# A change to a kernel

A Trainium2 kernel in raw Bass. Each change is traced through the code before it is run; then its result is given, and at the end why.

## The inputs

From the reference program:

~~~python
D_MODEL = 1024
BATCH = 1
SEQ = 1024
DEPTH = 1
MLA_HEADS = 8
Q_LORA_RANK = 256
KV_LORA_RANK = 128
QK_NOPE_DIM = 64
QK_ROPE_DIM = 32
V_HEAD_DIM = 64
ROPE_THETA = 10000.0
Q_BLOCK = 128
SSM_GROUP = 16
SSM_GROUPS = 32
SSM_WIDTH = SSM_GROUP * SSM_GROUPS
SSM_STATE = 64
DT_MIN = 0.001
DT_MAX = 0.1
D_FF = 2816
FFN_RES = 0.5
EPS = 1e-6
N_BRANCH = 2
MAX_POS_OFFSET = 4096
OFF_CQ = 0
OFF_CKV = OFF_CQ + Q_LORA_RANK
OFF_KR = OFF_CKV + KV_LORA_RANK
OFF_U = OFF_KR + QK_ROPE_DIM
OFF_GA = OFF_U + SSM_WIDTH
OFF_GS = OFF_GA + D_MODEL
IN_PROJ = OFF_GS + D_MODEL
kernel_name = "hybrid_mla_s5_macaron_encoder"
~~~

The reference program's inputs, by name, type and shape:

~~~text
x: float32 [1, 1024, 1024]
positions: int32 [1, 1024]
ffn1_norm: float32 [1, 1024]
ffn1_w_gate: float32 [1, 1024, 2816]
ffn1_w_up: float32 [1, 1024, 2816]
ffn1_w_down: float32 [1, 2816, 1024]
mix_norm: float32 [1, 1024]
w_in: float32 [1, 1024, 2976]
q_norm: float32 [1, 256]
w_uq: float32 [1, 256, 768]
kv_norm: float32 [1, 128]
w_ukv: float32 [1, 128, 1024]
w_o_attn: float32 [1, 512, 1024]
ssm_lambda_re: float32 [1, 2, 32, 64]
ssm_lambda_im: float32 [1, 2, 32, 64]
ssm_log_dt: float32 [1, 2, 32]
ssm_b_re: float32 [1, 2, 32, 64, 16]
ssm_b_im: float32 [1, 2, 32, 64, 16]
ssm_c_re: float32 [1, 2, 32, 16, 64]
ssm_c_im: float32 [1, 2, 32, 16, 64]
ssm_d: float32 [1, 512]
w_glu: float32 [1, 512, 1024]
b_glu: float32 [1, 1024]
w_o_ssm: float32 [1, 512, 1024]
w_out: float32 [1, 1024, 1024]
ffn2_norm: float32 [1, 1024]
ffn2_w_gate: float32 [1, 1024, 2816]
ffn2_w_up: float32 [1, 1024, 2816]
ffn2_w_down: float32 [1, 2816, 1024]
final_norm: float32 [1024]
~~~

## The kernel

This version passes the check below. Parts that the changes do not touch are left out, as marked.

~~~python
import math
from contextlib import ExitStack
import numpy as np
import concourse.bass as bass
from concourse import mybir
F32 = mybir.dt.float32
F32R = mybir.dt.float32r
I32 = mybir.dt.int32
ALU = mybir.AluOpType
ACT = mybir.ActivationFunctionType
AX = mybir.AxisListType
def two_pi_parts():
# ... lines 13 to 18 left out
P = 128
# ... lines 20 to 22 left out
ST = SEQ // P
# ... lines 24 to 42 left out
def semaphores(nc, ctx, tag):
    def sem(name):
        ctx.taken.append(nc.alloc_semaphore(f"{tag}_{name}"))
# ... lines 46 to 73 left out
class ColumnProduct:
    def __init__(self, nc, ctx, tag, w, tiles, rhs_hi, rhs_lo, psum, slot0=0, room=None, S=2):
        sb = lambda n, s, d=F32: ctx.enter_context(nc.sbuf_tensor(f"{tag}_{n}", s, d))
        sem = semaphores(nc, ctx, tag)
        self.K, self.S = w.shape[0] // P, S
        self.w, self.tiles, self.N = w.rearrange("(k p) f -> p k f", p=P), tiles, len(tiles)
# ... lines 80 to 91 left out
    def load(self, sp, n):
        if n >= self.N:
            return
        if n >= self.S:
            sp.wait_ge(self.lo_done, n - self.S + 1)
        sp.dma_start(self.raw[n % self.S][:], self.w[:, :, self.tiles[n]:self.tiles[n] + P]).then_inc(self.raw_in[n % self.S], 16)
    def high(self, act, n):
        if n >= self.N:
            return
        act.wait_ge(self.raw_in[n % self.S], 16 * (n // self.S + 1))
        if n >= self.S:
            act.wait_ge(self.mm_done, n - self.S + 1)
        act.copy(self.hi[:, n % self.S], self.raw[n % self.S][:]).then_inc(self.hi_done, 1)
    def low(self, dve, n):
        if n >= self.N:
            return
        dve.wait_ge(self.hi_done, n + 1)
        if n >= self.S:
            dve.wait_ge(self.mm_done, n - self.S + 1)
        dve.tensor_tensor(self.lo[:, n % self.S], self.raw[n % self.S][:], self.hi[:, n % self.S].bitcast(F32), ALU.subtract).then_inc(self.lo_done, 1)
    def product(self, pe, n, ready=None):
        pe.wait_ge(self.lo_done, n + 1)
        if n >= 2:
            pe.wait_ge(self.read[n % 2], n // 2)
        for k in range(self.K):
            if ready:
                ready(k)
            for half in range(2):
                sl = slice(half * HALF, (half + 1) * HALF)
                mm = three_passes(pe, self.ps[n % 2][:, half, :], self.hi[:, n % self.S, k, :], self.lo[:, n % self.S, k, :],
                                  self.rhs_hi[:, k, sl], self.rhs_lo[:, k, sl], k == 0, k == self.K - 1)
        mm.then_inc(self.mm_done, 1)
class RowProduct:
    def __init__(self, nc, ctx, tag, jobs, lhs, psum):
        sb = lambda n, s, d=F32: ctx.enter_context(nc.sbuf_tensor(f"{tag}_{n}", s, d))
        sem = semaphores(nc, ctx, tag)
        self.jobs, self.lhs, self.psum = jobs, lhs, psum
# ... lines 129 to 135 left out
    def load(self, sp, n):
        units = self.units()
        w, parts, width = self.jobs[units[n][0]]
        k = units[n][1]
        if n >= 2:
            sp.wait_ge(self.lo_done, n - 1)
        for at, cols in parts:
            sp.dma_start(self.raw[n % 2][:, at:at + cols.stop - cols.start], w[k * P:(k + 1) * P, cols]).then_inc(self.raw_in[n % 2], 16)
# ... lines 144 to 146 left out
    def high(self, act, n):
        units = self.units()
        if n >= len(units):
            return
        width = self.jobs[units[n][0]][2]
        act.wait_ge(self.raw_in[n % 2], self.arrived(n))
        if n >= 2:
            act.wait_ge(self.k_done, n - 1)
        act.copy(self.hi[:, n % 2, 0:width], self.raw[n % 2][:, 0:width]).then_inc(self.hi_done, 1)
    def low(self, eng, n):
        units = self.units()
        if n >= len(units):
            return
        width = self.jobs[units[n][0]][2]
        eng.wait_ge(self.hi_done, n + 1)
        if n >= 2:
            eng.wait_ge(self.k_done, n - 1)
        eng.tensor_tensor(self.lo[:, n % 2, 0:width], self.raw[n % 2][:, 0:width], self.hi[:, n % 2, 0:width].bitcast(F32), ALU.subtract).then_inc(self.lo_done, 1)
    def products(self, pe, ready=None):
        units = self.units()
        for n, (j, k) in enumerate(units):
# ... lines 168 to 172 left out
            for m in range(ST):
# ... lines 174 to 176 left out
                mm = three_passes(pe, self.psum[:, m, 0:width], hi, lo, self.hi[:, n % 2, 0:width], self.lo[:, n % 2, 0:width], k == 0, last)
# ... lines 178 to 186 left out
class Norm:
    def __init__(self, nc, ctx, tag, gain, rows, ident, nT_hi, nT_lo, psum, dump):
        sb = lambda n, s, d=F32: ctx.enter_context(nc.sbuf_tensor(f"{tag}_{n}", s, d))
        sem = semaphores(nc, ctx, tag)
        self.gain, self.rows, self.ident = gain, rows, ident
        self.hi, self.lo, self.psum, self.dump = nT_hi, nT_lo, psum, dump
# ... lines 193 to 196 left out
        self.s_xn, self.s_tr, self.s_hi, self.s_lo = map(sem, ("xn", "tr", "nhi", "nlo"))
    def load(self, sp):
        sp.dma_start(self.gb[:], self.gain.rearrange("(a d) -> a d", a=1).broadcast_to([P, D])).then_inc(self.s_gain, 16)
# ... lines 200 to 273 left out
GROUPS, STATE, SG = 32, 64, 16
T = P // SG
CH = SEQ // T
WIDTH = GROUPS * SG
SLOTS = 2 * T - 1
QR, KVR, NOPE, ROPE, VH, HEADS = 256, 128, 64, 32, 64, 8
# ... lines 280 to 286 left out
class Tables:
    CHUNK_AT, CHUNKS, PAIR = 35, 16, 2
    def __init__(self, nc, ctx, w, psum, ident, ring_at, tail_at, E_dram, C_dram, kern_dram, lam8_dram):
# ... lines 290 to 293 left out
        ctx.enter_context(nc.sbuf_tensor("tb_own", [P, 3 * KB // 4], F32))
# ... lines 295 to 350 left out
    def tensor(self, pe):
# ... lines 352 to 354 left out
        for c in range(2):
            mm = pe.transpose(self.turned_lam[:, c], self.lam_raw[:, c, :], self.ident[0:GROUPS, 0:GROUPS])
        mm.then_inc(s["tr_lam"], 1)
        for c in range(2):
# ... lines 359 to 362 left out
            for b in range(4):
                mm = pe.transpose(self.turned_c[:, b * P:(b + 1) * P], self.c_raw[:, c, b, :], self.ident[:])
            mm.then_inc(s["tr_c"], 1)
        for ch in range(self.CHUNKS):
# ... lines 367 to 370 left out
            for c in range(2):
                for g in range(self.PAIR):
                    mm = pe.transpose(self.turned_x[:, c, g, :], self.X[:, c, g].rearrange("p t i -> p (t i)"), self.ident[:])
# ... lines 374 to 379 left out
            for i in range(self.PAIR):
# ... lines 381 to 383 left out
                for c in range(2):
                    mm = pe.matmul(self.kern_out[0:SG, i, P:P + SG], self.Bb[:, c, g, :], self.C0[:, c, g, :], start=c == 0, stop=c == 1)
# ... lines 386 to 417 left out
    def vector(self, dve):
# ... lines 419 to 421 left out
        add = lambda o, a, b: link(dve.tensor_tensor(o, a, b, ALU.add))
# ... lines 423 to 548 left out
QUAD = ST // 2
KH = KT // 2
# ... lines 551 to 558 left out
def ffn_phase(nc, tag, gain, w_gate, w_up, w_down, rows, ident, psum, hidden, residual, x=None, finish=None, tables=None, ahead=0, following=None):
    with Phase(nc) as ctx:
        sb = lambda n, s, d=F32: ctx.enter_context(nc.sbuf_tensor(f"{tag}_{n}", s, d))
# ... lines 562 to 574 left out
        S = at("S", [P, 4, KH, P], F32, "S")
# ... lines 576 to 604 left out
        s_sum, s_hi, s_lo, s_mm = map(sem, ("sum", "hi", "lo", "mm"))
# ... lines 606 to 635 left out
        def _(sp):
            def load_matrix(n):
                p, j = n // 2, n % 2
                for t in range(2):
                    at = (p + t * PAIRS) * P
                    sp.dma_start(raw[j][:, :, t * P:(t + 1) * P], weights[j][:, :, at:at + P]).then_inc(s_raw[j], 16)
# ... lines 642 to 650 left out
                sp.dma_start(h_raw[v % 8][:], hidden[(k,) + STORED[q]]).then_inc(s_hraw[v % 8], 16)
            def take(m):
                if m < ahead:
                    return
                if x is not None:
# ... lines 656 to 671 stand in the diff
            if tb:
                tb.sync(sp)
            for p in range(PAIRS):
                for j in range(2):
                    n = 2 * p + j
                    if n + 2 < MATS:
                        sp.wait_ge(s_lo, place(n, PRODUCTS - 1) + 1)
                        load_matrix(n + 2)
# ... lines 680 to 685 left out
            sp.wait_ge(s_lo, PRODUCTS * MATS)
# ... lines 687 to 706 left out
            for v in range(12, UNITS):
                if v == 2 * PAIRS:
                    for m in range(ST):
                        sp.dma_start(rows[:, m, :], residual[m * P:(m + 1) * P, :]).then_inc(s_res, 16)
                    if closing:
                        sp.dma_start(fgain[:], closing[0].rearrange("(a d) -> a d", a=1).broadcast_to([P, D])).then_inc(s_fgain, 16)
# ... lines 713 to 725 left out
        def _(act):
            def square(m):
                if x is not None:
                    act.wait_ge(s_x[m], 16)
                if m > ahead:
                    act.wait_ge(s_sq, m - ahead)
                act.activation(dump[:], rows[:, m, :], ACT.Square, accum_out=stat[:, 0, m:m + 1]).then_inc(s_sq, 1)
            def squares(i):
                square(2 * i)
                square(2 * i + 1)
                norm.root(act, i - ahead // 2, slice(2 * i, 2 * i + 2))
# ... lines 737 to 740 left out
            def sums_high(m):
                if m == 0:
                    act.wait_ge(s_sq, ST - ahead)
# ... lines 744 to 749 left out
            def high(n, q):
                j = n % 2
                src = (raw[j][:, 0:4, 0:P], S[:, 1], raw[j][:, 4:8, 0:P], S[:, 2], S[:, 0], raw[j][:, 4:8, P:], S[:, 3])[q]
                summed = (0, 2, 0, 3, 1, 0, 4)[q]
                if n:
                    act.wait_ge(s_mm, place(n - 1, q) + 1)
                elif q >= 3:
                    act.wait_ge(s_tr, ALL_TURNED)
                if summed:
                    act.wait_ge(s_sum, 4 * n + summed)
                else:
                    act.wait_ge(s_raw[j], 32 * (n // 2 + 1))
                act.copy(A_hi[:, q], src).then_inc(s_hi, 1)
# ... lines 763 to 786 left out
            def unit_high(v):
# ... lines 788 to 790 left out
                elif v == 0:
                    act.wait_ge(s_lo, PRODUCTS * MATS)
# ... lines 793 to 856 left out
        def low_half(eng, n, q):
# ... lines 858 to 860 left out
            eng.tensor_tensor(A_lo[:, q], src, A_hi[:, q].bitcast(F32), ALU.subtract).then_inc(s_lo, 1)
        @block.vector
        def _(dve):
            def rstd(i):
                norm.inverse(dve, i - ahead // 2, slice(2 * i, 2 * i + 2))
            def variance(i):
                dve.wait_ge(s_sq, 2 * i + 2 - ahead)
                norm.var(dve, i - ahead // 2, slice(2 * i, 2 * i + 2))
            def scaled(m):
                if m == ahead:
                    dve.wait_ge(s_gain, 16)
                if x is None:
                    dve.wait_ge(s_kept[m], 16)
                dve.scalar_tensor_tensor(out=rows[:, m, :], in0=rows[:, m, :], scalar=stat[:, 3, m:m + 1],
                                         in1=gb[:], op0=ALU.mult, op1=ALU.mult).then_inc(s_xn, 1)
            def normalised(i):
                variance(i)
                rstd(i)
                scaled(2 * i)
                scaled(2 * i + 1)
# ... lines 881 to 888 left out
            def low(n, q):
                low_half(dve, n, q)
# ... lines 891 to 898 left out
            def pair_sum(p, i):
# ... lines 900 to 903 left out
                out, a, b, op = ((g[:, 1], h[:, 3], h[:, 1], ALU.add), (g[:, 2], g[:, 1], h[:, 0], ALU.subtract),
                                 (g[:, 3], h[:, 0], h[:, 3], ALU.subtract), (h[:, 3], h[:, 2], g[:, 2], ALU.subtract))[i]
                dve.tensor_tensor(out, a, b, op).then_inc(s_hs, 1)
            tables_on = beside(dve, "dve")
            if not ahead:
                normalised(0)
# ... lines 910 to 916 stand in the diff
            if not ahead:
# ... lines 918 to 923 stand in the diff
            low(1, 2)
            sums_low(1)
            sums_low(2)
            sums_low(3)
            for q in (1, 3, 4, 5, 6):
                low(0, q)
            def matrix(n):
# ... lines 931 to 933 left out
                for q in range(PRODUCTS):
                    dve.wait_ge(s_mm, place(n, q) + 1)
                    if q == 1:
                        dve.wait_ge(s_t1, n + 1)
                        dve.tensor_tensor(t2, bank(b), t1_of(n), ALU.add).then_inc(s_t2, 1)
# ... lines 939 to 943 left out
                    if q == 3:
                        dve.tensor_tensor(t3, bank(b), t1_of(n), ALU.add).then_inc(s_t3, 1)
                    if q == 4:
# ... lines 947 to 949 left out
                        dve.tensor_tensor(dst[:, 1], bank(c), t3, ALU.add).then_inc(s_c22, 1)
                    if q == 5:
                        dve.tensor_tensor(dst[:, 2], bank(b), t3, ALU.add).then_inc(s_c21, 1)
                    if q == 6:
                        dve.wait_ge(s_t2, n + 1)
                        dve.tensor_tensor(dst[:, 3], bank(c), t2, ALU.add).then_inc(s_c12, 1)
                    if n + 1 < MATS:
                        if n or q not in LOW_BLOCKS:
                            low(n + 1, q)
# ... lines 959 to 974 left out
            def into(out, src, done, round_, i):
                if round_:
                    dve.wait_ge(done, (round_ - 1) * QUAD + i + 1)
                dve.scalar_tensor_tensor(out=out, in0=src, scalar=0.5, in1=out, op0=ALU.mult, op1=ALU.add).then_inc(done, 1)
            low_left, low_right = (lambda i: rows[:, i, left]), (lambda i: rows[:, i, right])
            high_left, high_right = (lambda i: rows[:, QUAD + i, left]), (lambda i: rows[:, QUAD + i, right])
            def evict(q, i):
                tile_done(dve, q, i)
                bank_ = unit_bank(q, i)
                if q == 3:
                    dve.wait_ge(s_u1, i + 1)
                    dve.tensor_tensor(u1[:, i, :], bank_, u1[:, i, :], ALU.add).then_inc(s_v, 1)
# ... lines 987 to 1000 left out
            def spread(i):
                dve.wait_ge(s_v, i + 1)
                dve.wait_ge(s_u5, i + 1)
                dve.tensor_tensor(u5[:, i, :], u1[:, i, :], u5[:, i, :], ALU.add).then_inc(s_w, 1)
# ... lines 1005 to 1077 left out
        def _(pool):
            def combine(i):
# ... lines 1080 to 1083 left out
                pool.wait_ge(s_xn, QUAD + i + 1 - ahead)
# ... lines 1085 to 1090 left out
            def sums(n, part=slice(0, 4)):
# ... lines 1092 to 1094 left out
                for i, (a, b, op, q) in list(enumerate(((A21, A22, ALU.add, 4), (S[:, 0], A11, ALU.subtract, 1),
                                                   (A11, A21, ALU.subtract, 3), (A12, S[:, 1], ALU.subtract, 6))))[part]:
                    if n:
                        pool.wait_ge(s_lo, place(n - 1, q) + 1)
# ... lines 1099 to 1109 left out
        def _(pe):
# ... lines 1111 to 1136 left out
            def product(out, q, first, last):
                for k in range(KH):
                    mm = three_passes(pe, out, A_hi[:, q, k, :], A_lo[:, q, k, :], B_hi[:, q, k, :], B_lo[:, q, k, :], first and k == 0, last and k == KH - 1, not first)
                mm.then_inc(s_mm, 1)
# ... lines 1141 to 1167 left out
            def unit(v):
                q, k = v // PAIRS, v % PAIRS
                pe.wait_ge(s_dlo, 2 * v + 2)
                for i in range(QUAD):
# ... lines 1172 to 1180 left out
                    mm = three_passes(pe, unit_bank(q, i), hh[v % 2][0][:, i * P:(i + 1) * P], hh[v % 2][1][:, i * P:(i + 1) * P],
# ... lines 1182 to 1209 left out
def tools(nc, ctx, tag):
    sb = lambda n, s, d=F32: ctx.enter_context(nc.sbuf_tensor(f"{tag}_{n}", s, d))
    return sb, semaphores(nc, ctx, tag)
def project_phase(nc, w, rows, ident, psum, nT_hi, nT_lo, u, kept, latent_rows, trig_rows, E_dram):
    with Phase(nc) as ctx:
# ... lines 1215 to 1234 left out
        def _(sp):
# ... lines 1236 to 1240 left out
            sp.dma_start(pos[Rp, :], w["positions"][0:1, :].broadcast_to([64, SEQ])).then_inc(s_pos, 16)
            sp.dma_start(cst[:], w["rope_const"]).then_inc(s_cst, 16)
            for part, gain in zip(parts, (w["q_norm"], w["kv_norm"])):
                sp.dma_start(gz[:, part], gain[0:1, :].broadcast_to([P, part.stop - part.start])).then_inc(s_gz, 16)
# ... lines 1245 to 1259 left out
        def _(act):
# ... lines 1261 to 1282 left out
            for m in range(ST):
                rp.wait_bank(act, 1, m)
                act.copy(u[:, :, m, :], psum[:, m, :].rearrange("p (g i) -> p g i", i=SG)).then_inc(rp.read, 1)
        @block.vector
        def _(dve):
            norm.dve(dve)
            link = Chain(dve, s_zlink)
            for n in range(NU):
# ... lines 1291 to 1301 left out
                if n == KT + 5:
                    dve.wait_ge(s_zsq, 2 * ST)
                    for i, part in enumerate(parts):
                        dve.tensor_scalar(zstat[:, 1, i], zstat[:, 0, i], 1.0 / (part.stop - part.start), EPS, ALU.mult, ALU.add).then_inc(s_zvar, 1)
# ... lines 1306 to 1316 left out
        def _(pe):
            for m in range(ST):
                norm.pe(pe, m)
            pe.wait_ge(norm.s_lo, ST)
            rp.products(pe)
class Gates:
    def __init__(self, nc, ctx, tag, w_in, nT_hi, nT_lo, psum, gates, room):
        sb, sem = tools(nc, ctx, tag)
        self.gp = ColumnProduct(nc, ctx, tag, w_in, [OFF_GA + n * P for n in range(2 * D // P)], nT_hi, nT_lo, psum, room=room)
        self.N, self.gates = 2 * D // P, gates
# ... lines 1327 to 1329 left out
    def store(self, sp, n):
        gp = self.gp
        for half in range(2):
            if half == 0:
                sp.wait_ge(self.first, n + 1)
            else:
                sp.wait_ge(gp.read[n % 2], n // 2 + 1)
            sp.dma_start(self.gates[n * P:(n + 1) * P, half * HALF:(half + 1) * HALF], self.sig[:, half, :]).then_inc(self.out[half], 16)
    def sync(self, sp):
        for n in range(self.N):
            if n + 2 < self.N:
                self.gp.load(sp, n + 2)
            self.store(sp, n)
        for half in range(2):
            sp.wait_ge(self.out[half], 16 * self.N)
    def sigmoid(self, act, n):
        gp = self.gp
        act.wait_ge(gp.mm_done, n + 1)
        for half in range(2):
            if n:
                act.wait_ge(self.out[half], 16 * n)
            act.activation(self.sig[:, half, :], gp.ps[n % 2][:, half, :], ACT.Sigmoid).then_inc(gp.read[n % 2] if half else self.first, 1)
        gp.high(act, n + 2)
GATES_FIRST = 13
BLOCKS = 4
GATES_AFTER = (13, 14, None, 15)
def ssm_phase(nc, w, rows, rows_at, ident, psum, nT_hi, nT_lo, u, gates, kern_dram, C_dram, lam8_dram):
    with Phase(nc) as ctx:
        sb, sem = tools(nc, ctx, "ss")
        lam8 = sb("lam8", [P, 2, 2, GROUPS])
        UT = sb("UT", [P, GROUPS, CH])
        H = sb("H", [P, CH + 1, 2, GROUPS])
        prod = sb("prod", [P, 2, 2, GROUPS])
        C_mat = sb("C_mat", [P, 2, GROUPS, P])
        M = C_mat[:, 0]
        Db = C_mat[:, 1, 0:4, :].rearrange("p a x -> p (a x)").rearrange("p (g i) -> p g i", i=SG)
        E_mat = chunk_states(rows)
        y = UT
        Hn = [rows[:, 4 + 2 * i:6 + 2 * i, :].rearrange("p a (x s) -> p (a x) s", s=P).rearrange("p (c g) s -> p c g s", c=2) for i in range(2)]
        side = Gates(nc, ctx, "ga", w["w_in"][0], nT_hi, nT_lo, psum, gates, rows_at)
        names = "lam d m c ut utc ud within wadd e ec zero mul sum scan fw bw y ysum gelu".split()
        s = {n: sem(n) for n in names}
        NQ = GROUPS // 4
        PB = GROUPS // BLOCKS
# ... lines 1374 to 1384 stand in the diff
            sp.wait_ge(s["ud"], NQ)
            sp.dma_start(C_mat[:], C_dram.rearrange("c p g x -> p c g x")).then_inc(s["c"], 16)
            side.sync(sp)
        @block.tensor
        def _(pe):
            for q in range(NQ):
                if q >= 4:
                    pe.wait_ge(s["utc"], q - 3)
                for g in range(4):
                    mm = pe.transpose(psum[:, 4 + q % 4, g * P:(g + 1) * P], u[:, 4 * q + g, :, :].rearrange("p t i -> p (t i)"), ident[:])
                mm.then_inc(s["ut"], 1)
            def states(q):
                c, g0 = q // NQ, q % NQ * 4
                if q < 4:
                    pe.wait_ge(s["utc"], NQ - 3 + q)
                else:
                    pe.wait_ge(s["ec"], 2 * (q - 3))
                for g in range(4):
                    mm = pe.matmul(psum[:, 4 + q % 4, g * P:(g + 1) * P], E_mat[c][:, g0 + g, :], UT[:, g0 + g, :], start=True, stop=True)
# ... lines 1404 to 1418 stand in the diff
            for b in range(BLOCKS):
                pe.wait_ge(s["fw"], 2 * b + 2)
                pe.wait_ge(s["bw"], 2 * b + 2)
                for q in (2 * b, 2 * b + 1):
                    if q >= 4:
                        pe.wait_ge(s["ysum"], q - 3)
                    for g in range(4 * q, 4 * q + 4):
                        for c in range(2):
                            mm = pe.matmul(psum[:, 4 + q % 4, g % 4 * P:(g % 4 + 1) * P], Hn[b % 2][:, c, g % PB, :], C_mat[:, c, g, :], start=c == 0, stop=c == 1)
                    mm.then_inc(s["y"], 1)
                if GATES_AFTER[b] is not None:
                    side.gp.product(pe, GATES_AFTER[b])
        @block.scalar
        def _(act):
            def state(q):
                c, g0 = q // NQ, q % NQ * 4
                act.wait_ge(s["e"], q + 1)
                ps = psum[:, 4 + q % 4, :].rearrange("p (g c) -> p c g", g=4)
                act.copy(H[0:64, 1:CH + 1, c, g0:g0 + 4], ps[0:64]).then_inc(s["ec"], 1)
                act.copy(H[64:128, CH:0:-1, c, g0:g0 + 4], ps[64:128]).then_inc(s["ec"], 1)
# ... lines 1439 to 1447 stand in the diff
                else:
                    act.wait_ge(s["fw"], 2 * b)
                if b >= 2:
                    act.wait_ge(s["y"], 2 * b - 2)
                for c in range(2):
# ... lines 1453 to 1457 left out
            for n in range(GATES_FIRST - 1):
                side.sigmoid(act, n)
            forward(0)
            forward(1)
            side.sigmoid(act, GATES_FIRST - 1)
            for b in range(BLOCKS):
                if b + 2 < BLOCKS:
                    forward(b + 2)
                gelu(b)
                if GATES_AFTER[b] is not None:
                    side.sigmoid(act, GATES_AFTER[b])
        @block.gpsimd
# ... lines 1470 to 1479 stand in the diff
            for q in range(NQ):
                dve.wait_ge(s["ut"], q + 1)
                dve.tensor_copy(UT[:, 4 * q:4 * q + 4, :], psum[:, 4 + q % 4, :].rearrange("p (g c) -> p g c", g=4)).then_inc(s["utc"], 1)
            dve.memset(H[:, 0], 0.0).then_inc(s["scan"], 1)
            for q in range(NQ):
# ... lines 1485 to 1491 stand in the diff
                now = H[:, n:n + 1].rearrange("p a r g -> p a (r g)").broadcast_to([P, 2, 2 * GROUPS])
                dve.wait_ge(s["scan"], n + 1)
                dve.tensor_tensor(prod[:].rearrange("p c r g -> p c (r g)"), now, lam8[:].rearrange("p c r g -> p c (r g)"), ALU.mult).then_inc(s["mul"], 1)
                dve.wait_ge(s["mul"], n + 1)
                dve.tensor_tensor(H[:, n + 1], H[:, n + 1], prod[:, 0], ALU.add).then_inc(s["sum"], 1)
                dve.wait_ge(s["sum"], n + 1)
                dve.tensor_tensor(H[:, n + 1], H[:, n + 1], prod[:, 1, ::-1], ALU.add).then_inc(s["scan"], 1)
# ... lines 1499 to 1504 left out
            def block_sum(b):
                block_y = y[:, PB * b:PB * b + PB, :].rearrange("p a b -> p (a b)").rearrange("p (t g i) -> p g t i", t=T, i=SG)
                for q in (2 * b, 2 * b + 1):
                    dve.wait_ge(s["y"], q + 1)
                    dve.tensor_tensor(block_y[:, q % 2 * 4:q % 2 * 4 + 4], psum[:, 4 + q % 4, :].rearrange("p (g t i) -> p g t i", g=4, i=SG),
                                      u[:, 4 * q:4 * q + 4], ALU.add).then_inc(s["ysum"], 1)
# ... lines 1511 to 1518 left out
def glu_phase(nc, w, ident, psum, y, gates, partial):
    with Phase(nc) as ctx:
        sb, sem = tools(nc, ctx, "gl")
        NB = WIDTH // P
# ... lines 1523 to 1528 left out
        glu = ColumnProduct(nc, ctx, "glu", w["w_glu"][0], order, yT_hi, yT_lo, psum, S=3)
        wos = ColumnProduct(nc, ctx, "wos", w["w_o_ssm"][0], [n * P for n in range(KT)], sT_hi, sT_lo, psum, 4, S=3)
        s_b, s_t, s_hi, s_lo, s_sig, s_vhi, s_vlo = map(sem, ("b", "t", "yhi", "ylo", "sig", "vhi", "vlo"))
# ... lines 1532 to 1534 left out
        NT = 2 * NB
# ... lines 1536 to 1539 left out
        def _(sp):
            sp.dma_start(bias[:], w["b_glu"][0].rearrange("(n p) -> p n", p=P), allow_slow_non_contiguous=True).then_inc(s_b, 16)
            for n in range(glu.N):
                glu.load(sp, n)
            for n in range(3):
                wos.load(sp, n)
            for n in range(2):
                sp.dma_start(gate[:, n, :], gates[D + n * P:D + (n + 1) * P, :]).then_inc(s_g[n], 16)
            for n in range(KT):
                wos.load(sp, n + 3)
# ... lines 1550 to 1555 left out
        @block.tensor
        def _(pe):
            for n in range(NT):
                b, tq = n // 2, n % 2
                if n >= 4:
                    pe.wait_ge(s_lo, n - 3)
# ... lines 1562 to 1570 stand in the diff
        def _(act):
            for n in range(NT):
                act.wait_ge(s_t, n + 1)
                act.copy(dest(yT_hi, n // 2, n % 2), bank(n)).then_inc(s_hi, 1)
                if n >= 3 and n < 6:
                    glu.high(act, n - 3)
            act.wait_ge(s_b, 16)
            for b in range(NB):
                if b == NB - 1:
                    for n in range(3):
                        wos.high(act, n)
                act.wait_ge(glu.mm_done, 2 * b + 1)
                if b:
                    act.wait_ge(glu.read[1], b)
                act.activation(two(sig[:]), glu.ps[0], ACT.Sigmoid, bias=bias[:, NB + b:NB + b + 1]).then_inc(glu.read[0], 1)
                glu.high(act, 2 * b + 3)
                act.wait_ge(glu.read[1], b + 1)
                act.copy(sT_hi[:, b, :], val[:, b % 2, :]).then_inc(s_vhi, 1)
                glu.high(act, 2 * b + 4)
            for n in range(KT):
                wos.high(act, n + 3)
        @block.vector
        def _(dve):
            for n in range(NT):
                dve.wait_ge(s_hi, n + 1)
                dve.tensor_tensor(dest(yT_lo, n // 2, n % 2), bank(n), dest(yT_hi, n // 2, n % 2).bitcast(F32), ALU.subtract).then_inc(s_lo, 1)
                if n >= 3 and n < 6:
                    glu.low(dve, n - 3)
            dve.wait_ge(s_b, 16)
            for b in range(NB):
                if b == NB - 1:
                    for n in range(3):
                        wos.low(dve, n)
                dve.wait_ge(glu.mm_done, 2 * b + 2)
                dve.wait_ge(glu.read[0], b + 1)
                if b >= 2:
                    dve.wait_ge(s_vlo, b - 1)
                dve.scalar_tensor_tensor(out=two(val[:, b % 2, :]), in0=glu.ps[1], scalar=bias[:, b:b + 1], in1=two(sig[:]),
                                         op0=ALU.add, op1=ALU.mult).then_inc(glu.read[1], 1)
                glu.low(dve, 2 * b + 3)
                dve.wait_ge(s_vhi, b + 1)
                dve.tensor_tensor(sT_lo[:, b, :], val[:, b % 2, :], sT_hi[:, b, :].bitcast(F32), ALU.subtract).then_inc(s_vlo, 1)
                glu.low(dve, 2 * b + 4)
            for n in range(KT):
# ... lines 1615 to 1619 left out
                wos.low(dve, n + 3)
def attention_phase(nc, w, ident, psum, rows_at, latent_rows, trig_rows, aT_hi, aT_lo):
    with Phase(nc) as ctx:
        sb, sem = tools(nc, ctx, "at")
        KD, HALF_R, LAG, SLOTS_P, PARTS = NOPE + ROPE, ROPE // 2, 2, 3, 2
        PROJECT_AT, QUERIES_AT = (0, 1, 4, 5), (2, 3)
        C, S, Rp = slice(64, 96), slice(96, 128), slice(64, 128)
# ... lines 1627 to 1637 left out
        V = sb("V", [P, HEADS, ST, 2 * VH], F32R)
# ... lines 1639 to 1648 left out
        names = ("trig wv_in wv_hi wv_lo lt l_hi l_lo rot0 kr kr_hi kr_lo v_mm v_hi v_lo raw_in w_hi w_lo proj proj_act proj_dve rot q_sum q_hi q_lo "
                 "scores nmx exp recip inv inv_t scale tr tr_hi tr_lo pv spread sum av av_hi av_lo").split()
# ... lines 1651 to 1653 left out
        v_cols = w_ukv.rearrange("k (h c) -> k h c", h=HEADS)[:, :, NOPE:NOPE + VH]
        hs = lambda x: slice(x * HALF, (x + 1) * HALF)
        tile = lambda m: slice(m * P, (m + 1) * P)
        two = lambda ap: ap.rearrange("p (a b) -> p a b", a=2)
        G, NB = HEADS * ST, HEADS * 2
        JOBS = 4
        KP = ST // PARTS
        turned_bank = lambda x: psum[:, 4:6, :].rearrange("p b (k q) -> p (b k) q", q=P)[:, x * KP:(x + 1) * KP, :]
# ... lines 1662 to 1668 stand in the diff
        half_block = lambda g: g // 2 % 3
        pt = lambda a, g, x: a[:, half_block(g), x * KP:(x + 1) * KP, g % 2 * P:(g % 2 + 1) * P]
        def moving(a, J, k):
            first, second = 2 * J % 3, (2 * J + 1) % 3
            if second > first:
                return a[:, first:second + 1, k, :]
            return a[:, first::second - first, k, :]
        def job_after(g):
            h, qt = g // ST, g % ST
            return (h + 1, PROJECT_AT.index(qt)) if qt in PROJECT_AT and h + 1 < HEADS else None
# ... lines 1679 to 1683 left out
        def _(sp):
            for i in range(4):
                sp.dma_start(zrow[:, 2 * i:2 * i + 2, :], latent_rows[2 * i * P:(2 * i + 2) * P, :].rearrange("(m p) z -> p m z", p=P)).then_inc(s_rows[i], 16)
            def load(n):
                if n:
                    sp.wait_ge(s["w_lo"], n)
                nq = n * KD
                q = raw[:, 0:2 * P].rearrange("p (k f) -> p k f", k=2)
                sp.dma_start(q[:, :, 0:KD], w_uq[:, :, nq:nq + KD]).then_inc(s["raw_in"], 16)
                sp.dma_start(q[:, :, KD:KD + HALF_R], w_uq[:, :, nq + NOPE + HALF_R:nq + KD]).then_inc(s["raw_in"], 16)
                sp.dma_start(q[:, :, KD + HALF_R:P], w_uq[:, :, nq + NOPE:nq + NOPE + HALF_R]).then_inc(s["raw_in"], 16)
                sp.dma_start(raw[:, 2 * P:], w_ukv[:, n * (NOPE + VH):n * (NOPE + VH) + NOPE]).then_inc(s["raw_in"], 16)
            load(0)
            sp.dma_start(trig[Rp, :], trig_rows).then_inc(s["trig"], 16)
            sp.dma_start(wv_raw[:].rearrange("p (h v) -> p h v", h=HEADS), v_cols).then_inc(s["wv_in"], 16)
            for n in range(1, HEADS):
                load(n)
        @block.tensor
        def _(pe):
# ... lines 1703 to 1707 left out
            def project(n, x):
                job = n * JOBS + x
                out = job_bank(n, x)
                if n == 0 and x == 0:
                    pe.wait_ge(s["l_lo"], ST)
                if x == 0:
                    pe.wait_ge(s["w_lo"], n + 1)
# ... lines 1715 to 1723 stand in the diff
                        mm = three_passes(pe, out, wq(w_hi, k), wq(w_lo, k), lT_hi[:, k, hs(x)], lT_lo[:, k, hs(x)], k == 0, k == 1)
                else:
                    mm = three_passes(pe, out[0:NOPE], wk(w_hi), wk(w_lo), lT_hi[:, 2, hs(x - 2)], lT_lo[:, 2, hs(x - 2)], True, True)
                mm.then_inc(s["proj"], 1)
            def scores(g):
                h, qt = g // ST, g % ST
                par = h % 2
                if qt == 0:
                    pe.wait_ge(s["q_lo"], h * 2 + 2)
                    pe.wait_ge(s["proj_dve"], (h + 1) * JOBS)
# ... lines 1734 to 1737 left out
                for half in range(2):
                    mm = three_passes(pe, psum[:, 2 * (g % 2) + half, :], QT_hi[0:KD, par, tile(qt)], QT_lo[0:KD, par, tile(qt)],
                                      KT_hi[0:KD, par, hs(half)], KT_lo[0:KD, par, hs(half)], True, True)
                mm.then_inc(s["scores"], 1)
# ... lines 1742 to 1751 left out
            def inverses(J):
                pe.wait_ge(s["inv"], J + 1)
                pe.wait_ge(s["proj_act"], min(2 * JOBS + 2 * J, HEADS * JOBS))
                pe.wait_ge(s["proj_dve"], min(2 * JOBS + 2 * J, HEADS * JOBS))
                for i in range(4):
                    t = pe.transpose(inv_out[:, i * P:(i + 1) * P], inv[:, i, :], ident[:])
                t.then_inc(s["inv_t"], 1)
            def values(J, part):
                if part == 0:
# ... lines 1761 to 1766 stand in the diff
                if part == 1:
                    mm.then_inc(s["pv"], 1)
            for x in range(JOBS):
                project(0, x)
            pe.wait_ge(s["wv_lo"], 1)
# ... lines 1772 to 1790 left out
        def _(act):
            def split(n):
                act.wait_ge(s["raw_in"], n * 64 + 64)
                if n:
                    act.wait_ge(s["proj"], n * JOBS)
                act.copy(w_hi[:], raw[:]).then_inc(s["w_hi"], 1)
            def project(n, x):
                bank = job_bank(n, x)
                act.wait_ge(s["proj"], n * JOBS + x + 1)
                if x < 2:
                    if n:
                        act.wait_ge(s["q_lo"], (n - 1) * 2 + x + 1)
                    act.mul(qf[0:NOPE, x, :], bank[0:NOPE], SCALE).then_inc(s["proj_act"], 1)
                else:
                    if n >= 2:
                        act.wait_ge(s["scores"], (n - 1) * ST)
                    act.copy(KT_hi[0:NOPE, n % 2, hs(x - 2)], bank[0:NOPE]).then_inc(s["proj_act"], 1)
            def queries(n, x):
                act.wait_ge(s["q_sum"], n * 2 + x + 1)
                act.wait_ge(s["proj_act"], n * JOBS + x + 1)
# ... lines 1811 to 1827 left out
            def scaled(J):
                act.wait_ge(s["inv_t"], J + 1)
                if J:
                    act.wait_ge(s["av"], J)
                act.copy(scale[:], inv_out).then_inc(s["scale"], 1)
# ... lines 1833 to 1856 left out
            for m in range(ST):
                act.wait_ge(s["v_mm"], m + 1)
                act.copy(V[:, :, m, 0:VH], v_bank(m).rearrange("p (h v) -> p h v", h=HEADS)).then_inc(s["v_hi"], 1)
# ... lines 1860 to 1882 left out
        def _(dve):
# ... lines 1884 to 1886 left out
            def project(n, x):
                bank = job_bank(n, x)
                dve.wait_ge(s["proj"], n * JOBS + x + 1)
                dve.wait_ge(s["proj_act"], n * JOBS + x + 1)
                if x < 2:
# ... lines 1892 to 1894 left out
                    dve.scalar_tensor_tensor(out=qf[C, x, :], in0=bank[C], scalar=SCALE, in1=trig[C, hs(x)], op0=ALU.mult, op1=ALU.mult).then_inc(s["proj_dve"], 1)
                else:
                    dve.tensor_tensor(KT_lo[0:NOPE, n % 2, hs(x - 2)], bank[0:NOPE], KT_hi[0:NOPE, n % 2, hs(x - 2)].bitcast(F32), ALU.subtract).then_inc(s["proj_dve"], 1)
# ... lines 1898 to 1911 left out
            def attended(J):
# ... lines 1913 to 1915 left out
                dve.tensor_tensor(spread[:], pv_out[0:VH], spread[:], ALU.add).then_inc(s["sum"], 1)
# ... lines 1917 to 1919 left out
                dve.wait_ge(s["sum"], J + 1)
# ... lines 1921 to 1930 left out
            for half in range(2):
# ... lines 1932 to 1934 left out
                dve.tensor_tensor(krT[C, hs(half)], krT[C, hs(half)], other[C, hs(half)], ALU.add).then_inc(s["kr"], 1)
# ... lines 1936 to 2005 left out
def merge_phase(nc, w, psum, rows, kept, aT_hi, aT_lo, gates, partial, gain):
    with Phase(nc) as ctx:
# ... lines 2008 to 2019 left out
        s_sum, s_hi, s_lo, s_kept = sem("sum"), sem("hi"), sem("lo"), sem("kept")
# ... lines 2021 to 2023 left out
        def load(sp, u):
            if u >= 2:
                sp.wait_ge(s_wo_lo, u - 1)
            sp.dma_start(wo_raw[:, u % 2, :], w_out[u % KT * P:(u % KT + 1) * P, :]).then_inc(s_wo[u % 2], 16)
        def high(act, u):
            act.wait_ge(s_wo[u % 2], 16 * (u // 2 + 1))
            if u >= 2:
                act.wait_ge(s_unit, u - 1)
            act.copy(wo_hi[:, u % 2, :], wo_raw[:, u % 2, :]).then_inc(s_wo_hi, 1)
        def low(dve, u):
            dve.wait_ge(s_wo_hi, u + 1)
            dve.tensor_tensor(wo_lo[:, u % 2, :], wo_raw[:, u % 2, :], wo_hi[:, u % 2, :].bitcast(F32), ALU.subtract).then_inc(s_wo_lo, 1)
        def add(dve, share, i):
# ... lines 2037 to 2129 left out
        def _(pe):
# ... lines 2131 to 2134 left out
            for u in range(NU):
# ... lines 2136 to 2139 left out
                for i in range(QUAD):
# ... lines 2141 to 2143 left out
                    for half in range(2):
                        sl = slice(half * HALF, (half + 1) * HALF)
                        mm = three_passes(pe, psum[:, 2 * i + half, :], mT_hi[:, k, m * P:(m + 1) * P], mT_lo[:, k, m * P:(m + 1) * P],
# ... lines 2147 to 2151 left out
def build(nc, w, out):
    gates = nc.dram_tensor("gates", [2 * D, SEQ], F32, kind="Internal").ap()
    partial = nc.dram_tensor("partial", [D, SEQ], F32, kind="Internal").ap()
    kept = nc.dram_tensor("kept", [SEQ, D], F32, kind="Internal").ap()
# ... lines 2156 to 2161 left out
    with ExitStack() as ctx:
        rows_at = -(-nc.sbuf_base // 32) * 32
        rows = ctx.enter_context(nc.sbuf_tensor("rows", [P, ST, D], F32))
        ident = ctx.enter_context(nc.sbuf_tensor("ident", [P, P], F32))
        psum = ctx.enter_context(nc.psum_tensor("psum", [P, 8, HALF], F32))
# ... lines 2167 to 2169 left out
        with ExitStack() as outer:
            u = outer.enter_context(nc.sbuf_tensor("u", [P, GROUPS, T, SG], F32))
            with ExitStack() as inner:
                nT_hi, nT_lo = (inner.enter_context(nc.sbuf_tensor(n, [P, KT, SEQ], F32R)) for n in ("nT_hi", "nT_lo"))
# ... lines 2174 to 2206 left out
~~~

## The check

Each version is built for the chip and then run in the instruction-level simulator with its race detector on. The run must end, and the outputs must be finite and agree with the reference within bounds. A version can fail by a data race, a semaphore race, a deadlock, NaN or inf, wrong values, a read of memory that it has not written, or a refusal by the build. The simulator fills memory that was never written with NaN and refuses most reads of bytes that still belong to an earlier tile. The race detector takes semaphore waits and drains, with what follows from them, as order. Queue order serves between TensorE's matmuls and transposes, except in the row-tile case below; on another engine it does not order a compute instruction's write after an earlier compute instruction's read, whatever the distance. It also counts as data races, when nothing orders them, two engines on one PSUM bank and 32-partition quadrant, reads included; two matmuls from different row tiles of one tiling mode into one bank and quadrant; and two Pool instructions in which different Q7 cores both read or both write the same 16 partitions, the cores being counted from each operand's start partition. A wait on an engine's compute instruction covers its earlier compute instructions. Most reads of SBUF or PSUM bytes last written under another tensor's name are refused, padding included.

## Change 1, to the kernel above

~~~diff
--- before.py
+++ after.py
@@ -656,16 +656,18 @@
                     sp.dma_start(rows[:, m, :], x[m * P:(m + 1) * P, :]).then_inc(s_x[m], 16)
                 else:
                     sp.dma_start(residual[m * P:(m + 1) * P, :], rows[:, m, :]).then_inc(s_kept[m], 16)
-            if ahead:
-                load_matrix(0)
             take(0)
             take(1)
+            if ahead:
+                take(QUAD)
+                take(QUAD + 1)
+                load_matrix(0)
             sp.dma_start(gb[:], gain.rearrange("(a d) -> a d", a=1).broadcast_to([P, D])).then_inc(s_gain, 16)
             take(2)
             take(3)
             if not ahead:
                 load_matrix(0)
-            for m in range(QUAD, ST):
+            for m in range(QUAD + ahead // 2, ST):
                 take(m)
             load_matrix(1)
             sp.wait_ge(s_tr, ALL_TURNED)
@@ -910,7 +912,8 @@
                 normalised(1)
             lows_low(0)
             if ahead:
-                normalised(2)
+                variance(2)
+                rstd(2)
             lows_low(1)
             low(0, 0)
             low(0, 2)
@@ -918,6 +921,9 @@
                 normalised(2)
             lows_low(2)
             lows_low(3)
+            if ahead:
+                scaled(QUAD)
+                scaled(QUAD + 1)
             normalised(3)
             low(1, 0)
             sums_low(0)
@@ -1374,11 +1380,11 @@
         block = ctx.enter_context(nc.Block())
         @block.sync
         def _(sp):
+            side.gp.load(sp, 0)
+            sp.dma_start(Db, w["ssm_d"][0:1, :].rearrange("a (g i) -> a g i", i=SG).broadcast_to([P, GROUPS, SG])).then_inc(s["d"], 16)
             for t in range(T):
                 at = (T - 1 - t) * SG
                 sp.dma_start(M[t * SG:(t + 1) * SG], kern_dram[:, :, at:at + P]).then_inc(s["m"], 16)
-            sp.dma_start(Db, w["ssm_d"][0:1, :].rearrange("a (g i) -> a g i", i=SG).broadcast_to([P, GROUPS, SG])).then_inc(s["d"], 16)
-            side.gp.load(sp, 0)
             side.gp.load(sp, 1)
             sp.dma_start(lam8[:].rearrange("p a b g -> p (a b g)"), lam8_dram).then_inc(s["lam"], 16)
             sp.wait_ge(s["within"], NQ)
@@ -1404,15 +1410,18 @@
                 mm.then_inc(s["e"], 1)
             for q in range(2 * NQ):
                 states(q)
+            side.gp.product(pe, 0)
             pe.wait_ge(s["m"], 16 * T)
             for q in range(NQ):
-                if q >= 4:
+                if q < 4:
+                    pe.wait_ge(s["ec"], 2 * (2 * NQ - 3 + q))
+                else:
                     pe.wait_ge(s["wadd"], q - 3)
                 for g in range(4 * q, 4 * q + 4):
-                    mm = pe.matmul(psum[:, q % 4, g % 4 * P:(g % 4 + 1) * P], UT[:, g, :], M[:, g, :], start=True, stop=True)
+                    mm = pe.matmul(psum[:, 4 + q % 4, g % 4 * P:(g % 4 + 1) * P], UT[:, g, :], M[:, g, :], start=True, stop=True)
                 mm.then_inc(s["within"], 1)
             pe.wait_ge(s["wadd"], NQ)
-            for n in range(GATES_FIRST):
+            for n in range(1, GATES_FIRST):
                 side.gp.product(pe, n)
             pe.wait_ge(s["ec"], 4 * NQ)
             pe.wait_ge(s["c"], 16)
@@ -1439,9 +1448,9 @@
             for q in range(NQ):
                 state(q)
             side.gp.high(act, 0)
-            side.gp.high(act, 1)
             for q in range(NQ, 2 * NQ):
                 state(q)
+            side.gp.high(act, 1)
             def forward(b):
                 if b == 0:
                     act.wait_ge(s["scan"], CH)
@@ -1470,10 +1479,12 @@
         def _(pool):
             pool.wait_ge(s["d"], 16)
             for q in range(NQ):
+                if q == NQ - 2:
+                    side.gp.low(pool, 0)
                 pool.wait_ge(s["ut"], q + 1)
                 g = slice(4 * q, 4 * q + 4)
                 pool.tensor_tensor(u[:, g], u[:, g], Db[:, g].unsqueeze(2).broadcast_to([P, 4, T, SG]), ALU.mult).then_inc(s["ud"], 1)
-            for n in range(side.N):
+            for n in range(1, side.N):
                 side.gp.low(pool, n)
         @block.vector
         def _(dve):
@@ -1485,7 +1496,7 @@
                 g = slice(4 * q, 4 * q + 4)
                 dve.wait_ge(s["ud"], q + 1)
                 dve.wait_ge(s["within"], q + 1)
-                dve.tensor_tensor(u[:, g], psum[:, q % 4, :].rearrange("p (g t i) -> p g t i", g=4, i=SG), u[:, g], ALU.add).then_inc(s["wadd"], 1)
+                dve.tensor_tensor(u[:, g], psum[:, 4 + q % 4, :].rearrange("p (g t i) -> p g t i", g=4, i=SG), u[:, g], ALU.add).then_inc(s["wadd"], 1)
             dve.wait_ge(s["lam"], 16)
             dve.wait_ge(s["ec"], 4 * NQ)
             for n in range(CH - 1):
@@ -1562,9 +1573,8 @@
                 for t in range(4):
                     mm = pe.transpose(psum[:, 4 + n % 4, t * P:(t + 1) * P], yb[:, b, 4 * tq + t, :], ident[:])
                 mm.then_inc(s_t, 1)
-            pe.wait_ge(s_lo, NT)
             for n in range(glu.N):
-                glu.product(pe, n)
+                glu.product(pe, n, (lambda k: pe.wait_ge(s_lo, 2 * k + 2)) if n == 0 else None)
             for n in range(KT):
                 wos.product(pe, n, (lambda k: pe.wait_ge(s_vlo, k + 1)) if n == 0 else None)
         @block.scalar
@@ -1662,7 +1672,7 @@
         pv_out = psum[:, 6, :]
         latent_bank = lambda m: psum[:, m, 0:3 * P].rearrange("p (k s) -> p k s", k=3)
         v_bank = lambda m: psum[:, 4 + m % 4, :]
-        job_bank = lambda n, x: psum[:, x if n == 0 else 7, :]
+        job_bank = lambda n, x: psum[:, x if n == 0 else 6 + x % 2, :]
         inv_out = psum[0:VH, 7, :]
         wq = lambda a, k: a[:, k * P:(k + 1) * P]
         wk = lambda a: a[:, 2 * P:]
@@ -1715,9 +1725,11 @@
                 if n == 1 and x == 0:
                     pe.wait_ge(s["v_lo"], ST)
                 elif n:
-                    pe.wait_ge(s["proj_act"], job)
-                    pe.wait_ge(s["proj_dve"], job)
+                    pe.wait_ge(s["proj_act"], job - 1)
+                    pe.wait_ge(s["proj_dve"], job - 1)
                     if n >= 2 and x in (0, 2):
+                        pe.wait_ge(s["sum"], 2 * n - 3 + x // 2)
+                    if n >= 2 and x in (1, 3):
                         pe.wait_ge(s["scale"], 2 * n - 3 + x // 2)
                 if x < 2:
                     for k in range(2):
@@ -1761,6 +1773,8 @@
                     pe.wait_ge(s["tr_lo"], (4 * J + 4) * PARTS)
                     if J:
                         pe.wait_ge(s["sum"], J)
+                    pe.wait_ge(s["proj_act"], min(2 * JOBS + 2 * J, HEADS * JOBS))
+                    pe.wait_ge(s["proj_dve"], min(2 * JOBS + 2 * J, HEADS * JOBS))
                 for k in range(4 * part, 4 * part + 4):
                     pe.matmul(pv_out, V[:, J // 2, k, :], moving(PT_hi, J, k), start=k == 0, stop=False)
                     mm = pe.matmul(pv_out, V[:, J // 2, k, :], moving(PT_lo, J, k), start=False, stop=k == ST - 1)
~~~

### Trace

1. Hunks in order.
 - ffn sync: when `ahead`, `take(QUAD)` and `take(QUAD + 1)` go before `load_matrix(0)`; the tail loop starts at `QUAD + ahead // 2`. Touches s_kept, s_raw.
 - ffn vector: `normalised(2)` is split; `scaled(4)`, `scaled(5)` go behind `lows_low(3)`. Touches rows, stat, s_xn.
 - ssm sync: `load(sp, 0)` and Db go before M.
 - ssm tensor: `product(pe, 0)` goes before the within matmuls, which move from banks 0-3 to 4-7 with new `ec` waits; the later loop starts at 1.
 - ssm scalar: `high(act, 1)` goes behind all states.
 - ssm gpsimd: `low(pool, 0)` goes before q = 6; the later loop starts at 1.
 - ssm vector: the wadd operand bank moves.
 - glu: `s_lo` NT is replaced by a per-k wait.
 - attention: `job_bank` alternates banks 6 and 7; waits become `job - 1`; `sum` guards x = 0, 2 and `scale` guards x = 1, 3; `values` waits on proj_act and proj_dve.

2. ffn sync: is each tile taken once? The old `if ahead: normalised(2)` and `if not ahead: normalised(0)` fit ahead = 4. Then `take(0..3)` return at `if m < ahead`, 4 and 5 go early, and the loop is range(6, 8). With ahead = 0 it is range(4, 8), as before. No new sp wait appears, and `scaled` still waits `s_kept[m]` before rewriting rows in place. Closed.

3. ffn vector: `variance(2)` waits s_sq 2*2+2-4 = 2, so Act's reads of rows 4 and 5 precede the in-place writes. `scaled(4)` still meets `if m == ahead: dve.wait_ge(s_gain, 16)`. The norm chain sees indices 0 then 1 in the same order. `scaled` itself has no wait on the reciprocal; any such wait lies inside `norm.inverse`, left out, and `rstd(2)` is still issued first.

4. Could the deferral deadlock? Pool `combine(0)` waits s_xn >= QUAD+0+1-4 = 1, now met only after `lows_low(3)`. That hurts only if `lows_low(1..3)`, `low(0,0)` or `low(0,2)` needs a combined tile. In the ahead = 0 order, `lows_low(0)`, `lows_low(1)` and the two lows precede `normalised(2)`, so those four do not. For `lows_low(2)` and `lows_low(3)` the PE and Act orders are left out. The consumers of combined tiles are named `sums_low`, and all four stand later than `scaled(5)`. Act's `sums_high(0)` first waits on s_sq. No printed line makes a cycle.

5. ssm loads: Db is `C_mat[:, 1, 0:4]` and M is `C_mat[:, 0]`, disjoint, so their order is free. C_mat is overwritten only after `wait_ge(s["within"], NQ)` and `wait_ge(s["ud"], NQ)`, both kept.

6. Do hi and lo slot 0, placed at rows_at, run over E_mat? `high(act, 0)` stays after `state(0..7)`; `state(7)` waits e >= 8, so all c = 0 state matmuls are complete. `low(pool, 0)` waits hi_done >= 1, hence inherits e >= 8. The earlier Pool slot therefore has the same order as before. The exact placement is in lines left out, but the ordering is not weakened. `high(1)` only moves later.

7. ssm deadlock: Pool does q = 0..5 on `d` and `ut`, then blocks for hi_done 1. That needs e 1..8, from PE states 0..7, which need `utc` (DVE copies on `ut`) and `ec` (Act). Neither needs Pool. PE then issues states 8..15, and `product(0)` waits lo_done 1, which Pool gives. DVE's wadd for q = 6 waits ud 7, which comes after low(0). `low(1)` waits hi_done 2, after state(15), which needs e 16; PE has issued that before product(0). Acyclic.

8. Within banks: state q uses bank 4+q%4 and Act increments `ec` twice per state. q = 0 waits 2*13 = 26: states 0..12 copied, and bank 4 was last used by state 12. q = 3 waits 32: state 15, bank 7. q = 4 waits wadd 1, freeing bank 4; q = 7 waits wadd 4. DVE reads `4 + q % 4`, matching. The y matmuls start after `wait_ge(s["wadd"], NQ)`. The gate products use slot0 = 0, banks 0-3, which nothing else in the phase now uses, so Act's `sigmoid(0)` may read banks 0 and 1 while within runs.

9. Early `sigmoid(0)` then calls `high(2)`, which waits raw_in[0] 32. sp issues load 2 after within, ud and lo_done 1. PE reaches within without needing sigmoid(0). `sigmoid(1)` waits out >= 16, stored after `first` 1. Closed. Lo and hi counts remain in n order: Pool does 0, then 1..15.

10. glu: K = 512/128 = 4 = NB. k = 0 waits s_lo 2, covering n = 0, 1 (block 0, both halves); k = 3 waits 8 = NT. DVE's s_lo follows s_hi, so the hi part is covered. Transposes write banks 4-7 and glu writes 0-3. All eight transposes precede the product on PE. wos, in banks 4-7, comes after product 0's k = 3 wait, so DVE and Act reads of those banks are over. `product` calls `ready(k)` before the halves; the other glu products pass None. DVE's `low(0)` is issued at n = 3 and needs nothing from the product.

11. Attention, project to project: job 8 (n = 2, x = 0, bank 6) waits 7, covering jobs 0..6; the last bank-6 job is 6. Job 9 in bank 7 waits 8, covering job 7. Job 5 waits 4, and its bank 7 was freed by v_lo ST at job 4. Job 6 waits 5, covering job 4. Act and DVE increment once per job, and Act has at most one per x, so counts name jobs.

12. Project against values and inverses: J covers g = 4J..4J+3, two J per head. Project(2,0) waits sum 1 (values 0 read); (2,2) waits sum 2; (2,1) waits scale 1; (2,3) waits scale 2. In reverse, values(0) and inverses(0) wait 8, all of head 1; J = 1 waits 10, jobs 8 and 9; J = 12 onward caps at 32. `attended` reads `pv_out[0:VH]` with `spread`, so sum follows both reads of bank 6. Inverses remain guarded by their old proj waits on bank 7.

13. Deadlock there? values(0,0) needs project(1,3), issued at g = 5. The PE step order is left out. The old `inverses(0)` wait of 8 and the old scale wait 1 in project(2,0) place inverses(0) between g = 5 and g = 8. values(0) needs g = 3's transposes, which LAG = 2 puts near g = 5, so steps 6 and 7, free of projects, fit. Project(2,0) waiting for sum 1 needs values(0) and `attended(0)` ahead of DVE's own project(2,0); those orders are also unprinted. On PE the old code demanded sum 1 only at values(1). This is a possible cycle, not one the printed lines show.

14. Weighing: every bank reuse has a count that matches; operands and dtypes are unchanged in kind. The riskiest new access is project in bank 6 beside pv_out, closed by `pe.wait_ge(s["sum"], 2 * n - 3 + x // 2)` one way and the proj waits in `values` the other. The remaining doubt is deadlock through unprinted queue order in attention or ffn. The forecast is a pass.

Verdict before the run: it passes the check (chance of passing: 77 in 100).

### Result

The version passed the check. It also gave the right result on a Trainium2 chip.

## Why change 1 passed

A near version failed with a data race:

~~~text
RaceCondition: Single-core race (core 0)
READ(rows) without proper synchronization with prior op WRITE(ga_hi_8850) which is Activation instruction #527, but this READ is only synchronized with Activation instructions through #526.
Prior Instruction I-10003 : ACT TensorCopy wait:S[ga_raw_in0]>=16 out=[dt.float32r@ga_hi_8850_set:[[2048, 128], [1, 1024]]] in=[dt.float32@ga_raw0_set:[[1024, 128], [1, 1024]]]  update:S[ga_hi_done]++1
[cut]
~~~

From that version to this one:

~~~diff
--- before.py
+++ after.py
@@ -1446,6 +1446,8 @@
                 act.copy(H[0:64, 1:CH + 1, c, g0:g0 + 4], ps[0:64]).then_inc(s["ec"], 1)
                 act.copy(H[64:128, CH:0:-1, c, g0:g0 + 4], ps[64:128]).then_inc(s["ec"], 1)
+            for q in range(NQ):
+                state(q)
             side.gp.high(act, 0)
-            for q in range(2 * NQ):
+            for q in range(NQ, 2 * NQ):
                 state(q)
             side.gp.high(act, 1)
@@ -1476,7 +1478,8 @@
         @block.gpsimd
         def _(pool):
-            side.gp.low(pool, 0)
             pool.wait_ge(s["d"], 16)
             for q in range(NQ):
+                if q == NQ - 2:
+                    side.gp.low(pool, 0)
                 pool.wait_ge(s["ut"], q + 1)
                 g = slice(4 * q, 4 * q + 4)
~~~

The first overwrite of the `rows` storage was the weakest place. `E_mat = chunk_states(rows)` lives there, and `Gates` places its buffers with `room=rows_at`. The message pairs a WRITE of `ga_hi_8850` (slot 0: 1024 fp32r, 4 KiB per partition) with a READ of `rows`.

In the near version `side.gp.high(act, 0)` stood ahead of every `state(q)`. Its only wait, as the message prints, was `ga_raw_in0` >= 16, the weight load. Nothing held the copy behind PE's `states`. The message does not name the reader; a c = 0 matmul on `E_mat[c]` is likely.

Here `high(act, 0)` follows `state(0)` to `state(7)`. `state(7)` executes `act.wait_ge(s["e"], q + 1)` with q = 7. With NQ = 8, those eight `mm.then_inc(s["e"], 1)` cover every c = 0 matmul. `low(pool, 0)` waits `hi_done` 1 and inherits that order. The kernel before change 1 had the same order, which protected it there.

The deciding rule is from the check and the message: engines are ordered only by semaphore waits and drains, with what follows from them. The Trainium skill's overview agrees that unsynced concurrent access is a hazard. The passing version also gave the right result on a chip; the near version on a chip is not run.

The trace in hindsight. Step 6 decided it: `state(7)` waits e >= 8, so the c = 0 matmuls are complete before the copy into hi slot 0. That is the very order the near version lacked.



Left-out lines carried parts of steps 3 (`norm.inverse`), 4 (the PE and Act order), 6 (hi and lo placement), 12 (the first `pv_out` read, in `spread_out`) and 13 (the PE and DVE order in attention). ahead = 4 in step 2 was inferred. The pass settles the deadlock doubts of steps 4 and 13 for this build; the message confirms that `ga_hi` shares bytes with `rows`.

To carry over. When a buffer is laid over storage that matmuls still read, and its first write is moved on another engine's queue, check that a wait ahead of the write counts the completion of every one of those matmuls.
